# A change to a kernel

A Trainium2 kernel in Tile for eight cores. Each change is traced through the code before it is run; then its result is given, and at the end why.

## The inputs

From the reference program:

~~~python
D_MODEL = 2048
BATCH = 1
SEQ = 256
DEPTH = 2
N_A_LAYERS = DEPTH // 2
N_B_LAYERS = DEPTH - N_A_LAYERS
MLA_HEADS = 16
Q_LORA = 512
KV_LORA = 512
QK_NOPE = 128
QK_ROPE = 64
QK_HEAD = QK_NOPE + QK_ROPE
V_HEAD = 128
MLA_WIDTH = MLA_HEADS * V_HEAD
A_IN_COLS = Q_LORA + KV_LORA + QK_ROPE + MLA_WIDTH
ROPE_THETA = 10000.0
Q_BLOCK = 128
DIL_GROUPS = ((128, 1), (512, 4), (2048, 16))
N_GROUPS = 3
DIL_HEADS = 16
DIL_HEAD_DIM = 128
DIL_WIDTH = DIL_HEADS * DIL_HEAD_DIM
B_Q_COLS = N_GROUPS * DIL_WIDTH
B_IN_COLS = B_Q_COLS + DIL_WIDTH
KV_SHARED_COLS = 2 * N_GROUPS * DIL_WIDTH
LOOKBACK = 128
BAND_BLK = 128
ALIBI_MAX = 8.0
EPS = 1e-6
NEG_INF = -1e30
kernel_name = "yoco_mla_dilated_alibi_hybrid"
_drawn_inputs = setup_float32
def setup_float32(seed: int = 0) -> dict:
    key = jax.random.key(0)
    ks = jax.random.split(key, 20)
    f32 = jnp.float32
    def w(k, shape, fan_in):
        return jax.random.normal(k, shape, f32) * (fan_in ** -0.5)
    def gain(k, shape):
        return 1.0 + 0.02 * jax.random.normal(k, shape, f32)
    nA, nB = N_A_LAYERS, N_B_LAYERS
    return {
        "x": jax.random.normal(ks[0], (BATCH, SEQ, D_MODEL), f32),
        "a_ln": gain(ks[1], (nA, D_MODEL)),
        "a_w_in": w(ks[2], (nA, D_MODEL, A_IN_COLS), D_MODEL),
        "a_ln_q": gain(ks[3], (nA, Q_LORA)),
        "a_w_q_up": w(ks[4], (nA, Q_LORA, MLA_HEADS * QK_HEAD), Q_LORA),
        "a_ln_kv": gain(ks[5], (nA, KV_LORA)),
        "a_w_kv_up": w(ks[6], (nA, KV_LORA, MLA_HEADS * (QK_NOPE + V_HEAD)), KV_LORA),
        "a_q_norm": gain(ks[7], (nA, QK_HEAD)),
        "a_k_norm": gain(ks[8], (nA, QK_HEAD)),
        "a_w_o": w(ks[9], (nA, MLA_WIDTH, D_MODEL), MLA_WIDTH),
        "kv_ln": gain(ks[10], (D_MODEL,)),
        "kv_w": w(ks[11], (D_MODEL, KV_SHARED_COLS), D_MODEL),
        "kv_k_norm": gain(ks[12], (N_GROUPS, DIL_HEAD_DIM)),
        "b_ln": gain(ks[13], (nB, D_MODEL)),
        "b_w_in": w(ks[14], (nB, D_MODEL, B_IN_COLS), D_MODEL),
        "b_q_norm": gain(ks[15], (nB, N_GROUPS, DIL_HEAD_DIM)),
        "b_w_o": w(ks[16], (nB, DIL_WIDTH, D_MODEL), DIL_WIDTH),
    }
def setup_float32(seed=0):
    import zlib
    import numpy as np
    out = dict(_drawn_inputs(seed))
    spreads = {}
    factors = {'a_ln': 8.0,
     'a_ln_q': 8.0,
     'a_ln_kv': 8.0,
     'a_q_norm': 8.0,
     'a_k_norm': 8.0,
     'kv_ln': 8.0,
     'kv_k_norm': 8.0,
     'b_ln': 8.0,
     'b_q_norm': 8.0}
    for name, (base, spread) in spreads.items():
        noise = np.random.default_rng([zlib.crc32(name.encode()), seed]).standard_normal(out[name].shape)
        drawn = base * np.exp(spread * noise) if base else spread * noise
        out[name] = __import__('jax').numpy.asarray(drawn.astype(out[name].dtype))
    for name, factor in factors.items():
        out[name] = (out[name] * factor).astype(out[name].dtype)
    return out
def setup_inputs():
    return {k: jnp.asarray(v).astype(jnp.bfloat16) for k, v in setup_float32(0).items()}
~~~

## The kernel

This version passes the check below.

~~~python
import math
import ml_dtypes
import numpy as np
import concourse.bass as bass
from concourse import mybir
F32 = mybir.dt.float32
F16 = mybir.dt.float16
BF = mybir.dt.bfloat16
ACT = mybir.ActivationFunctionType
ALU = mybir.AluOpType
AX = mybir.AxisListType.X
GROUPS = [list(range(8))]
EPS = 1e-6
NB = 2
KT = 16
DILS = (1, 4, 16)
NEG = -1e30
DEPTH = 4
def input_shard_spec():
    return {}
def _tables():
    p = np.arange(128)
    ident = np.eye(128, dtype=np.float32)
    half = 32
    inv = (10000.0 ** (-np.arange(half, dtype=np.float32) / half)).astype(np.float32)
    rope = []
    for b in range(NB):
        ang = (p + 128 * b).astype(np.float32)[:, None] * inv[None, :]
        c, s = np.cos(ang), np.sin(ang)
        rope += [c, c, -s, s]
    rope = np.concatenate(rope, 1).astype(np.float32)
    i = (128 + p)[:, None]
    j = np.arange(256)[None, :]
    rel = i - j
    mask_a = np.where(rel >= 0, 0.0, NEG).astype(np.float32)
    slopes = 2.0 ** (-8.0 * np.arange(1, 17, dtype=np.float32) / 16.0)
    valid = [(rel >= 0) & (rel % d == 0) & (rel // d <= 128) for d in DILS]
    rope = np.concatenate([rope, np.broadcast_to(slopes[None, :], (128, 16))], 1).astype(np.float32)
    mb = np.concatenate([np.where(v, 0.0, NEG) for v in valid] + [-rel], 1).astype(ml_dtypes.bfloat16)
    cb = np.concatenate([ident, mask_a], 1).astype(ml_dtypes.bfloat16)
    return cb, rope, mb
def kernel(tc, ins, outs):
    nc = tc.nc
    out = outs[0]
    V, S, T, G = nc.vector, nc.scalar, nc.tensor, nc.gpsimd
    idb_np, cst_np, mb_np = _tables()
    idb_d = nc.inline_tensor(idb_np, name="c_identb")
    cst_d = nc.inline_tensor(cst_np, name="c_consts")
    mb_d = nc.inline_tensor(mb_np, name="c_mask")
    from contextlib import ExitStack
    with ExitStack() as es:
        wp = es.enter_context(tc.sbuf_pool(name="weights", bufs=1))
        ap = es.enter_context(tc.sbuf_pool(name="acts", bufs=1))
        sp = es.enter_context(tc.sbuf_pool(name="small", bufs=2))
        pt = es.enter_context(tc.psum_pool(name="ps_t", bufs=2))
        pm = es.enter_context(tc.psum_pool(name="ps_m", bufs=3))
        psc = es.enter_context(tc.psum_pool(name="ps_s", bufs=1))
        po = es.enter_context(tc.psum_pool(name="ps_o", bufs=1))
        pid = nc.sync.partition_id()
        pidp = nc.gpsimd.partition_id()
        es.enter_context(tc.manual_schedule(engines={mybir.EngineType.PE, mybir.EngineType.DVE, mybir.EngineType.Activation,
                                                     mybir.EngineType.Pool}))
        def A(shape, dt, name):
            return ap.tile(shape, dt, name=name)
        def W(shape, name, tag=None):
            return wp.tile(shape, BF, name=name, tag=tag or name)
        def tiny(n, name, dt=F32):
            return sp.tile([128, n], dt, name=name, tag=name)
        payc = [A([128, 256], BF, f"payc{b}") for b in range(NB)]
        evc = [A([128, 8, 256], BF, f"evc{b}") for b in range(NB)]
        payq = [A([128, 1], F32, f"payq{b}") for b in range(NB)]
        evq = [A([128, 8, 1], F32, f"evq{b}") for b in range(NB)]
        payo = [A([128, 2, 128], F16, f"payo{b}") for b in range(NB)]
        evo = [A([128, 8, 256], F16, f"evo{b}") for b in range(NB)]
        payh = [A([128, 2, 128], F16, f"payh{b}") for b in range(NB)]
        evh = [A([128, 8, 256], F16, f"evh{b}") for b in range(NB)]
        hks = [A([128, KT, 128], F16, f"hk{b}") for b in range(NB)]
        pays = [A([128, 1], F32, f"pays{b}") for b in range(NB)]
        evs = [A([128, 8, 1], F32, f"evs{b}") for b in range(NB)]
        payg = [A([128, 2, 128], F16, f"payg{b}") for b in range(NB)]
        evg = [evc[b][:].bitcast(F16) for b in range(NB)]
        payf = [A([128, 256], BF, f"payf{b}") for b in range(NB)]
        evf = [evo[b][:].bitcast(BF).rearrange("p r c -> p (r c)").rearrange("p (h r c) -> p h r c", h=2, r=8) for b in range(NB)]
        S.preload_act_table_set("natural_log_exp_and_others")
        shared = [t[:] for grp in (evc, evo, evh, evs, evq) for t in grp]
        cc = es.enter_context(tc.collective(replica_groups=GROUPS, shared_outs=shared, sems=24))
        sem_it = iter(cc.sems)
        def gather(ev, pay):
            sem = next(sem_it)
            inc = cc.remote_dma_broadcast_einops(ev, pay, remote_sem=sem, repeat="R p f -> S p R f")
            cc.wait_inc(sem, inc, acquire=[ev])
        x_d = ins["x"][0]
        vecA = A([16, 128], BF, "vecA")
        cb = A([128, 384], BF, "cb")
        nc.sync.dma_start(out=cb[:, 0:128], in_=idb_d[:, 0:128])
        nc.sync.dma_start(out=vecA[:], in_=ins["a_ln"][0].rearrange("(k p) -> k p", p=128))
        idb = cb[:, 0:128]
        mask_a = cb[:, 128:384]
        xt = ap.tile([128, NB, 2048], BF, name="xt", tag="xt")
        w_in = ins["a_w_in"][0].rearrange("(k p) c -> p k c", p=128)
        wc = W([128, KT, 128], "wc", "wc")
        wkv = W([128, 4, 512], "wkv")
        def ldx(b, h):
            nc.sync.dma_start(out=xt[:, b, 1024 * h:1024 * h + 1024], in_=x_d[b * 128:(b + 1) * 128, 1024 * h:1024 * h + 1024])
        ldx(0, 0)
        ldx(0, 1)
        for h in range(4):
            ks = slice(4 * h, 4 * h + 4)
            nc.sync.dma_start(out=wc[:, ks, :], in_=w_in[:, ks, bass.ds(pid * 128, 128)])
        vecC = A([8, 128], BF, "vecC")
        vec = A([38, 128], BF, "vec")
        nc.sync.dma_start(out=vecC[0:4, :], in_=ins["a_ln_q"][0].rearrange("(k p) -> k p", p=128))
        nc.sync.dma_start(out=vecC[4:8, :], in_=ins["a_ln_kv"][0].rearrange("(k p) -> k p", p=128))
        cst = A([128, 272], F32, "cst")
        gB = A([128, 2, 192], BF, "gB")
        ldx(1, 0)
        ldx(1, 1)
        chain = []
        def ld(dst, src, after=None):
            i = nc.sync.dma_start(out=dst, in_=src)
            if after is not None:
                tc.add_manual_dep(i.ins, after.ins.name, mybir.DependencyInfo(mybir.DependencyClass.Sync, mybir.DependencyReason.DATA))
            if len(chain) >= DEPTH:
                tc.add_manual_dep(i.ins, chain[-DEPTH].ins.name,
                                  mybir.DependencyInfo(mybir.DependencyClass.Sync, mybir.DependencyReason.DATA))
            chain.append(i)
        wp_ = W([128, KT, 64], "wp_")
        wg = W([128, KT, 256], "wg", "wg")
        wkv_d = ins["a_w_kv_up"][0].rearrange("(k p) c -> p k c", p=128)
        wq_d = ins["a_w_q_up"][0].rearrange("(k p) c -> p k c", p=128)
        for h in range(2):
            ks = slice(8 * h, 8 * h + 8)
            ld(wp_[:, ks, :], w_in[:, ks, 1024:1088])
        for h in range(2):
            ks = slice(2 * h, 2 * h + 2)
            ld(wkv[:, ks, :], wkv_d[:, ks, bass.ds(pid * 512, 512)])
        ld(cst[:], cst_d[:, :])
        nc.sync.dma_start(out=gB[:, 1, :], in_=ins["a_k_norm"][0:1, :].to_broadcast([128, 192]))
        wq = W([128, 4, 384], "wq")
        for h in range(2):
            ks = slice(2 * h, 2 * h + 2)
            ld(wq[:, ks], wq_d[:, ks, bass.ds(pid * 384, 384)])
        nc.sync.dma_start(out=gB[:, 0, :], in_=ins["a_q_norm"][0:1, :].to_broadcast([128, 192]))
        kv_d = ins["kv_w"].rearrange("(k p) (t c) -> p k t c", p=128, t=6)
        bin_d = ins["b_w_in"][0].rearrange("(k p) (t c) -> p k t c", p=128, t=4)
        sl = bass.ds(pid * 256, 256)
        def load_b(dst, src, after=(), small=()):
            for q in range(4):
                ks = slice(4 * q, 4 * q + 4)
                ld(dst[:, ks], src[:, ks], after[q] if q < len(after) else None)
                if q < len(small):
                    nc.sync.dma_start(out=small[q][0], in_=small[q][1])
        load_b(wg[:], w_in[:, :, bass.ds(pid * 256 + 1088, 256)],
               small=((mask_a, idb_d[:, 128:384]), (vec[0:16, :], ins["kv_ln"].rearrange("(k p) -> k p", p=128)),
                      (vec[16:32, :], ins["b_ln"][0].rearrange("(k p) -> k p", p=128)), (vec[32:35, :], ins["kv_k_norm"][:, :])))
        nc.sync.dma_start(out=vec[35:38, :], in_=ins["b_q_norm"][0])
        xs = A([128, NB, 256], BF, "xs")
        ld(xs[:], x_d.rearrange("(b p) c -> p b c", p=128)[:, :, bass.ds(pid * 256, 256)])
        wo = W([128, KT, 256], "wo", "wo")
        load_b(wo[:], ins["a_w_o"][0].rearrange("(k p) c -> p k c", p=128)[:, :, sl])
        id32 = A([128, 128], F32, "id32")
        V.tensor_copy(id32[:], idb)
        id16 = A([128, 128], F16, "id16")
        V.tensor_copy(id16[:], idb)
        id16q = A([128, 128], F16, "id16q")
        V.tensor_scalar(out=id16q[:], in0=idb, scalar1=0.25, scalar2=None, op0=ALU.mult)
        ones = A([128, 1], BF, "ones")
        V.memset(ones[:], 1.0)
        rope_c = [cst[:, 128 * b:128 * b + 64] for b in range(NB)]
        rope_s = [cst[:, 64 + 128 * b:128 + 128 * b] for b in range(NB)]
        gT = A([128, 62], F32, "gT")
        lnc = A([128, 1], F32, "lnc")
        slo = A([128, 2], F32, "slo")
        def rsqrt(dst, src, bias=0.0):
            t = sp.tile([128, 8], F32, name="lnt", tag="lnt")
            n = src.shape[-1]
            S.activation(t[:, 0:n], src, ACT.Ln, bias=bias)
            S.activation(dst, t[:, 0:n], ACT.Exp, scale=-0.5)
        class Silu:
            def __init__(self, gps, r, nr):
                self.gps, self.r = gps, r
                self.e = sp.tile([128, 256], F32, name="sil_e", tag="sil_e", bufs=1)
                S.activation(self.e[:], gps, ACT.Exp, scale=nr)
            def s2(self, V=V):
                V.tensor_scalar(out=self.e[:], in0=self.e[:], scalar1=1.0, scalar2=1e18, op0=ALU.add, op1=ALU.min)
            def s3a(self):
                S.activation(self.e[:], self.e[:], ACT.Ln)
            def s3b(self):
                S.activation(self.e[:], self.e[:], ACT.Exp, scale=-1.0)
            def s3(self):
                self.s3a()
                self.s3b()
            def s4(self):
                self.sg = sp.tile([128, 256], F16, name="sil_g", tag="sil_g")
                V.scalar_tensor_tensor(out=self.sg[:], in0=self.gps, scalar=self.r, in1=self.e[:], op0=ALU.mult, op1=ALU.mult)
        def silu_T(sg, dst):
            ps = pt.tile([128, 2, 128], F16, name="sil_p", tag="tp")
            for j in range(2):
                T.transpose(ps[:, j, :], sg[:, 128 * j:128 * j + 128], id16[:])
            S.copy(dst, ps[:])
        xT = ap.tile([128, KT, 256], BF, name="xT", tag="xT")
        wch = W([128, KT, 128], "wch", "wch")
        wcl = W([128, KT, 128], "wcl", "wcl")
        wph = W([128, KT, 64], "wph", "wc")
        zt = sp.tile([128, 768], F32, name="zt", tag="sbuf_s")
        zb = zt[:, 0:256].bitcast(BF)
        V.memset(zb, 0.0)
        sgA = A([128, NB, 2, 128], F16, "sgA")
        krope = A([128, NB, 64], F32, "krope")
        khi = A([128, 3, 256], BF, "khi")
        klo = A([128, 3, 256], BF, "klo")
        vA = A([128, NB, 2, 128], F16, "vA")
        xsT = A([128, 2, 256], F32, "xsT")
        e1s, rxs, ixs, spes, rxq, nrx = [], [], [], [], [], []
        for b in range(NB):
            e1s.append(A([128, 1], F32, f"e1_{b}"))
            rxs.append(A([128, 1], F32, f"rx_{b}"))
            ixs.append(A([128, 1], F32, f"ix_{b}"))
            nrx.append(A([128, 1], F32, f"nrx_{b}"))
            rxq.append(A([128, 1], F32, f"rxq_{b}"))
            spes.append(A([128, 1], F32, f"spe_{b}"))
        def ropef(dst, src, b, nh, V=V):
            c = rope_c[b].unsqueeze(1).to_broadcast([128, nh, 64])
            s0 = rope_s[b][:, 0:32].unsqueeze(1).to_broadcast([128, nh, 32])
            s1 = rope_s[b][:, 32:64].unsqueeze(1).to_broadcast([128, nh, 32])
            t1 = sp.tile([128, 2, 64], F32, name="rp1", tag="rp1")
            t2 = sp.tile([128, 2, 64], F32, name="rp2", tag="rp2")
            V.tensor_tensor(out=t1[:, 0:nh, :], in0=src, in1=c, op=ALU.mult)
            V.tensor_tensor(out=t2[:, 0:nh, 0:32], in0=src[:, :, 32:64], in1=s0, op=ALU.mult)
            V.tensor_tensor(out=t2[:, 0:nh, 32:64], in0=src[:, :, 0:32], in1=s1, op=ALU.mult)
            V.tensor_tensor(out=dst, in0=t1[:, 0:nh, :], in1=t2[:, 0:nh, :], op=ALU.add)
        def warm(n, z):
            wz = pm.tile([128, 512], F32, name="warm", tag="mm")
            for i in range(n):
                T.matmul(wz[:], z[:, 0:128], z, start=True, stop=True)
        gst = {}
        def split_wc(q):
            ks = list(range(4 * q, 4 * q + 4))
            if q < 3:
                k = ks.pop(0)
                pr = sp.tile([128, 128], F32, name="wcp", tag="kn", bufs=2)
                G.tensor_scalar(out=pr[:], in0=wc[:, k, :], scalar1=gT[:, k:k + 1], scalar2=1.0, op0=ALU.mult, op1=ALU.mult)
                G.tensor_copy(wch[:, k, :], pr[:])
                G.tensor_tensor(out=wcl[:, k, :], in0=pr[:], in1=wch[:, k, :], op=ALU.subtract)
            for k in ks:
                S.activation(wch[:, k, :], wc[:, k, :], ACT.Copy, scale=gT[:, k:k + 1])
                V.scalar_tensor_tensor(out=wcl[:, k, :], in0=wc[:, k, :], scalar=gT[:, k:k + 1],
                                       in1=wch[:, k, :], op0=ALU.mult, op1=ALU.subtract)
        prs = {}
        def wp_prod(h):
            ks = slice(8 * h, 8 * h + 8)
            pr = sp.tile([128, 768], F32, name="wpr", tag="sbuf_s")
            prs[h] = pr[:, 0:512].rearrange("p (k c) -> p k c", k=8)
            (G, V)[h].tensor_tensor(out=prs[h], in0=wp_[:, ks, :], in1=gT[:, ks].unsqueeze(2).to_broadcast([128, 8, 64]), op=ALU.mult)
        def wp_hi(h):
            S.copy(wph[:, 8 * h:8 * h + 8, :], prs[h])
        def wp_lo(h):
            ks = slice(8 * h, 8 * h + 8)
            V.tensor_tensor(out=wp_[:, ks, :], in0=prs[h], in1=wph[:, ks, :], op=ALU.subtract)
        gqk = A([128, 192], F32, "gqk")
        def gain_qk():
            G.tensor_tensor(out=gqk[:, 0:128], in0=gB[:, 0, 0:128], in1=gB[:, 1, 0:128], op=ALU.mult)
            G.tensor_copy(gqk[:, 128:192], gB[:, 0, 128:192])
        def vec_A():
            pv = po.tile([128, 16], BF, name="pvA", tag="o")
            T.transpose(pv[:], vecA[:], cb[0:16, 0:16])
            V.tensor_copy(gT[:, 0:16], pv[:])
        def vec_C():
            pv = po.tile([128, 8], BF, name="pvC", tag="o")
            T.transpose(pv[:], vecC[:], cb[0:8, 0:8])
            V.tensor_copy(gT[:, 48:56], pv[:])
        def vec_rest():
            pv = pt.tile([128, 38], BF, name="pv", tag="tp")
            T.transpose(pv[:], vec[:], cb[0:38, 0:38])
            V.tensor_copy(gT[:, 16:48], pv[:, 0:32])
            V.tensor_copy(gT[:, 56:62], pv[:, 32:38])
        def vec_own():
            nc.gpsimd.tensor_copy(lnc[:], gT[:, bass.ds(pidp + 48, 1)])
        def x_T(b, qs, act=()):
            tk = slice(128 * b, 128 * b + 128)
            for q in qs:
                ps = pt.tile([128, 4, 128], BF, name="xps", tag="tp")
                for i in range(4):
                    k = 4 * q + i
                    T.transpose(ps[:, i, :], xt[:, b, 128 * k:128 * k + 128], idb)
                if q in act:
                    S.copy(xT[:, 4 * q:4 * q + 4, tk], ps[:])
                else:
                    V.tensor_copy(xT[:, 4 * q:4 * q + 4, tk], ps[:])
        def x_T2(b):
            ps = psc.tile([128, 2, 1024], BF, name="xps2", tag="sc")
            for k in range(8):
                T.transpose(ps[:, 0, 128 * k:128 * k + 128], xt[:, b, 1024 + 128 * k:1152 + 128 * k], idb)
            gst["xps2"] = ps
        def x_T2b(b):
            V.tensor_copy(xT[:, 8:16, 128 * b:128 * b + 128], gst["xps2"][:, 0, :].rearrange("p (k t) -> p k t", k=8))
        def x_scale(b, ks):
            for k in ks:
                G.tensor_scalar(out=hks[b][:, k, :], in0=xT[:, k, 128 * b:128 * b + 128], scalar1=gT[:, k:k + 1], scalar2=1.0,
                                op0=ALU.mult, op1=ALU.mult)
        def a_stage1(b, qs=range(4)):
            tk = slice(128 * b, 128 * b + 128)
            if ("cps", b) not in gst:
                gst["cps", b] = pm.tile([128, 128], F32, name="cps", tag="mm")
            cps = gst["cps", b]
            for q in qs:
                for k in (4 * q + 1, 4 * q + 2, 4 * q + 3, 4 * q):
                    T.matmul(cps[:], wch[:, k, :], xT[:, k, tk], start=(k == 1), stop=False)
                    T.matmul(cps[:], wcl[:, k, :], xT[:, k, tk], start=False, stop=(k == 12))
        def a_stage1b(b):
            cps = gst["cps", b]
            V.tensor_scalar(out=payc[b][:, 0:128], in0=cps[:], scalar1=lnc[:], scalar2=None, op0=ALU.mult)
            V.scalar_tensor_tensor(out=payc[b][:, 128:256], in0=cps[:], scalar=lnc[:], in1=payc[b][:, 0:128],
                                   op0=ALU.mult, op1=ALU.subtract)
            if b == 0:
                gather(evc[b][:], payc[b][:])
            sq = sp.tile([128, 128], BF, name="csq", tag="csq", bufs=1)
            S.activation(sq[:], cps[:], ACT.Square)
            gst["sq", b] = sq
        def a_stage1c(b):
            ssp = po.tile([128, 1], F32, name="ssp", tag="o")
            T.matmul(ssp[:], gst["sq", b][:], ones[:], start=True, stop=True)
            V.tensor_copy(payq[b][:], ssp[:])
            gather(evq[b][:], payq[b][:])
        def x_sq(b, hs=range(3), dve=()):
            if ("ssx", b) not in gst:
                gst["ssx", b] = tiny(3, "ssx")
            ssx = gst["ssx", b]
            for h in hs:
                c0, c1 = 768 * h, min(2048, 768 * h + 768)
                junk = sp.tile([128, 768], BF, name="xsq", tag="P")
                if h in dve:
                    V.scalar_tensor_tensor(out=junk[:, 0:c1 - c0], in0=xt[:, b, c0:c1], scalar=1.0, in1=xt[:, b, c0:c1],
                                           op0=ALU.mult, op1=ALU.mult, accum_out=ssx[:, h:h + 1])
                else:
                    S.activation(junk[:, 0:c1 - c0], xt[:, b, c0:c1], ACT.Square, accum_out=ssx[:, h:h + 1])
        def x_stats(b):
            V.tensor_reduce(out=ixs[b][:], in_=gst["ssx", b][:], axis=AX, op=ALU.add)
            V.tensor_scalar(out=ixs[b][:], in0=ixs[b][:], scalar1=1.0 / 2048, scalar2=EPS, op0=ALU.mult, op1=ALU.add)
            V.tensor_scalar(out=e1s[b][:], in0=ixs[b][:], scalar1=EPS, scalar2=None, op0=ALU.mult)
            rsqrt(rxs[b][:], ixs[b][:])
        def x_stats2(b):
            V.tensor_scalar(out=nrx[b][:], in0=rxs[b][:], scalar1=-1.0, scalar2=None, op0=ALU.mult)
            V.tensor_scalar(out=rxq[b][:], in0=rxs[b][:], scalar1=192 ** -0.5, scalar2=None, op0=ALU.mult)
        def a_kpe(b, ks=range(KT)):
            tk = slice(128 * b, 128 * b + 128)
            if ks[0] == 0:
                gst["kps", b] = pm.tile([128, 64], F32, name="kps", tag="mm")
            kps = gst["kps", b]
            for k in ks:
                T.matmul(kps[:], xT[:, k, tk], wph[:, k, :], start=(k == 0), stop=False)
                T.matmul(kps[:], xT[:, k, tk], wp_[:, k, :], start=False, stop=(k == KT - 1))
        def a_kpe2a(b):
            kps = gst["kps", b]
            junk2 = sp.tile([128, 64], BF, name="pesq", tag="pesq", bufs=1)
            S.activation(junk2[:], kps[:], ACT.Square, scale=rxq[b][:], accum_out=spes[b][:])
        def a_kpe2b(b):
            kps = gst["kps", b]
            kg = sp.tile([128, 1, 64], F32, name="kg", tag="kg")
            V.scalar_tensor_tensor(out=kg[:, 0, :], in0=kps[:], scalar=rxs[b][:], in1=gB[:, 1, 128:192], op0=ALU.mult, op1=ALU.mult)
            ropef(krope[:, b:b + 1, :], kg[:], b, 1, (V, G)[b])
        def a_kpe2(b):
            a_kpe2b(b)
            a_kpe2a(b)
        def a_gate(b, qs=range(4)):
            tk = slice(128 * b, 128 * b + 128)
            if qs[0] == 0:
                gst["gps", b] = pm.tile([128, 256], F32, name="gps", tag="mm")
            gps = gst["gps", b]
            for q in qs:
                for k in range(4 * q, 4 * q + 4):
                    T.matmul(gps[:], hks[b][:, k, :], wg[:, k, :], start=(k == 0), stop=(k == KT - 1))
        def a_silu(b):
            return Silu(gst["gps", b][:], rxs[b][:], nrx[b][:])
        def a_gate_T(b, sil):
            tk = slice(128 * b, 128 * b + 128)
            silu_T(sil.sg, sgA[:, b])
        def a_xs_T(b):
            tk = slice(128 * b, 128 * b + 128)
            ps = pt.tile([128, 2, 128], BF, name="xsp", tag="tp")
            for j in range(2):
                T.transpose(ps[:, j, :], xs[:, b, 128 * j:128 * j + 128], idb)
            V.tensor_scalar(out=xsT[:, :, tk], in0=ps[:], scalar1=1.0 / 16, scalar2=None, op0=ALU.mult)
        class Soft:
            def __init__(self, parts, n):
                self.n, self.ms, self.ss, self.dens = n, [], [], []
                for ps, scale, bia in parts:
                    s = sp.tile([128, 768], F32, name="sbuf_s", tag="sbuf_s")
                    dst = s[:, 0:n].rearrange("p (g k) -> p g k", g=ps.shape[1]) if len(ps.shape) == 3 else s[:, 0:n]
                    m = tiny(1, "mx")
                    V.tensor_tensor_reduce(out=dst, in0=ps, in1=bia, scale=scale, scalar=-3e38, op0=ALU.add, op1=ALU.max, accum_out=m[:])
                    V.tensor_scalar(out=m[:], in0=m[:], scalar1=-1.0, scalar2=None, op0=ALU.mult)
                    self.ms.append(m)
                    self.ss.append(s)
            def exp(self, i=0):
                n = self.n
                for s, m in ((self.ss[i], self.ms[i]),):
                    den = tiny(1, "den")
                    P = sp.tile([128, 768], F16, name="P", tag="P")
                    S.activation(P[:, 0:n], s[:, 0:n], ACT.Exp, bias=m[:], accum_out=den[:])
                    self.dens.append((P, den))
            def fin(self, i=0):
                if i == 0:
                    self.res = []
                for P, den in (self.dens[i],):
                    V.reciprocal(den[:], den[:])
                    dg = sp.tile([128, 128], F16, name="dg", tag="dg")
                    V.tensor_scalar(out=dg[:], in0=id16[:], scalar1=den[:], scalar2=None, op0=ALU.mult)
                    self.res.append((P, dg))
                return self.res
        def p_transpose(P, dg, n, act=False):
            PT = sp.tile([128, 768], F16, name="PT", tag="PT")
            nt = n // 128
            step = 3 if nt == 6 else 4
            for s0 in range(0, nt, step):
                s1 = min(nt, s0 + step)
                pp = pt.tile([128, 512], F32, name="ptp", tag="tp")
                for s in range(s0, s1):
                    T.matmul(pp[:, 128 * (s - s0):128 * (s - s0) + 128], P[:, 128 * s:128 * s + 128], dg[:],
                             start=True, stop=True)
                if s0 == 0 and not act:
                    V.tensor_copy(PT[:, 128 * s0:128 * s1], pp[:, 0:128 * (s1 - s0)])
                else:
                    S.copy(PT[:, 128 * s0:128 * s1], pp[:, 0:128 * (s1 - s0)])
            return PT
        def pv_mul(PTs, n, vtile, sg, dst, part=None, ev=None):
            nt = n // 128
            if part != 1:
                gst["ops"] = po.tile([128, 2, 128], F32, name="ops", tag="o")
            o = gst["ops"]
            cut = nt - nt // 3 if part is not None else nt
            js = [(j, s) for j in range(2) for s in (range(cut, nt) if part == 1 else range(cut))]
            if nt == 6:
                js = [(j, s) for j, s in js if s < 5] + [(j, s) for j, s in js if s == 5]
            for j, s in js:
                T.matmul(o[:, j, :], vtile(s, j), PTs[j][:, 128 * s:128 * s + 128], start=(s == 0 and j == 0), stop=(s == nt - 1),
                         skip_group_check=True)
            for j in range(2):
                if ev is not None and part != 0:
                    gst["pay"] = V.scalar_tensor_tensor(out=dst[:, j, :], in0=o[:, j, :], scalar=1.0 / 64, in1=sg[:, j, :],
                                                        op0=ALU.mult, op1=ALU.mult)
            if part == 0:
                return
            if ev is not None:
                for j in range(2):
                    gather(ev[:, :, 128 * j:128 * j + 128], dst[:, j, :])
                return
            gst["pay"] = V.scalar_tensor_tensor(out=dst, in0=o[:], scalar=1.0 / 64, in1=sg, op0=ALU.mult, op1=ALU.mult)
        class A2:
            def __init__(self, b):
                self.b = b
                self.nk = 128 * (b + 1)
                self.R = tiny(8, "R")
                self.sst = tiny(4, "sst")
            def kv(self):
                b = self.b
                if b == 0:
                    self.kvps = kvps = pm.tile([128, 2, 256], F32, name="kvps", tag="mm")
                else:
                    kv2 = psc.tile([128, 2, 512], F32, name="kvps", tag="sc")
                    self.kvps = kvps = kv2[:, 0, :].rearrange("p (j c) -> p j c", j=2)
                for i in range(4):
                    T.matmul(kvps[:, :, :], evc[b][:, 4 + i, 0:128], wkv[:, i, :], start=(i == 0), stop=False, skip_group_check=True)
                    T.matmul(kvps[:, :, 0:128], evc[b][:, 4 + i, 128:256], wkv[:, i, :].rearrange("p (j c) -> p j c", j=2)[:, :, 0:128],
                             start=False, stop=(i == 3), skip_group_check=True)
            def pre(self):
                b = self.b
                red = tiny(2, "red")
                V.tensor_reduce(out=red[:], in_=evq[b][:].rearrange("p (t r) o -> p t (r o)", t=2), axis=AX, op=ALU.add)
                self.it = it = tiny(2, "it")
                V.tensor_scalar(out=it[:], in0=red[:], scalar1=1.0 / 512, scalar2=e1s[b][:], op0=ALU.mult, op1=ALU.add)
                self.tq = tiny(1, "tq")
                V.tensor_scalar(out=self.tq[:], in0=it[:, 0:1], scalar1=192 * EPS, scalar2=None, op0=ALU.mult)
                self.rkv = rkv = tiny(1, "rkv")
                rsqrt(rkv[:], it[:, 1:2])
            def wk(self):
                self.w = w = tiny(1, "w")
                V.tensor_scalar(out=w[:], in0=spes[self.b][:], scalar1=EPS, scalar2=self.it[:, 1:2], op0=ALU.add, op1=ALU.mult)
            def ksq(self):
                jq = sp.tile([128, 192], BF, name="jq", tag="jq", bufs=1)
                for j in range(2):
                    S.activation(jq[:, 0:128], self.kvps[:, j, 0:128], ACT.Square, scale=192 ** -0.5, accum_out=self.sst[:, 2 + j:3 + j])
            def kvpost(self):
                b = self.b
                it, rkv, kvps = self.it, self.rkv, self.kvps
                R, sst = self.R, self.sst
                rsqrt(R[:, 2:4], sst[:, 2:4], self.w[:])
                self.kn = kn = sp.tile([128, 2, 128], F32, name="kn", tag="kn")
                self.kpe = kpe = sp.tile([128, 2, 64], F32, name="kpe", tag="kpe")
                V.tensor_scalar(out=R[:, 4:6], in0=R[:, 2:4], scalar1=it[:, 1:2], scalar2=rkv[:], op0=ALU.mult, op1=ALU.mult)
                for j in range(2):
                    S.activation(kn[:, j, :], kvps[:, j, 0:128], ACT.Copy, scale=R[:, 2 + j:3 + j])
            def kpost(self):
                b, R, kpe = self.b, self.R, self.kpe
                for j in range(2):
                    V.tensor_scalar(out=kpe[:, j, :], in0=krope[:, b, :], scalar1=R[:, 4 + j:5 + j], scalar2=None, op0=ALU.mult)
            def vpost(self):
                S.activation(vA[:, self.b], self.kvps[:, :, 128:256], ACT.Copy, scale=self.rkv[:])
            def q(self):
                b = self.b
                self.qps = qps = pm.tile([128, 2, 192], F32, name="qps", tag="mm")
                for i in range(4):
                    for hl in range(2):
                        T.matmul(qps[:], evc[b][:, i, 128 * hl:128 * hl + 128], wq[:, i, :],
                                 start=(i == 0 and hl == 0), stop=(i == 3 and hl == 1))
            def qpost(self):
                b, qps = self.b, self.qps
                self.qg = qg = sp.tile([128, 2, 192], F32, name="qg", tag="qg", bufs=1)
                V.tensor_tensor(out=qg[:], in0=qps[:], in1=gqk[:].unsqueeze(1).to_broadcast([128, 2, 192]), op=ALU.mult)
                self.qpe = qpe = sp.tile([128, 2, 64], F32, name="qpe", tag="qpe", bufs=1)
                ropef(qpe[:], qg[:, :, 128:192], b, 2)
            def rq(self):
                jq = sp.tile([128, 192], BF, name="jq", tag="jq", bufs=1)
                for j in range(2):
                    S.activation(jq[:], self.qps[:, j, :], ACT.Square, accum_out=self.sst[:, j:j + 1])
            def rq2(self):
                rsqrt(self.R[:, 0:2], self.sst[:, 0:2], self.tq[:])
            def tsplit(self, n0, n1, pe, hi, lo):
                ps = pt.tile([128, 3, 128], F32, name="qkp", tag="tp")
                T.transpose(ps[:, 0, :], n0, id32[:])
                T.transpose(ps[:, 1, :], n1, id32[:])
                T.transpose(ps[:, 2, :], pe[:].rearrange("p a b -> p (a b)"), id32[:])
                S.copy(hi, ps[:])
                V.tensor_tensor(out=lo, in0=ps[:], in1=hi, op=ALU.subtract)
            def tk(self):
                tk = slice(128 * self.b, 128 * self.b + 128)
                self.tsplit(self.kn[:, 0, :], self.kn[:, 1, :], self.kpe, khi[:, :, tk], klo[:, :, tk])
            def tq_(self):
                self.qhi = sp.tile([128, 3, 128], BF, name="qhi", tag="qhi", bufs=1)
                self.qlo = sp.tile([128, 3, 128], BF, name="qlo", tag="qlo", bufs=1)
                self.tsplit(self.qg[:, 0, 0:128], self.qg[:, 1, 0:128], self.qpe, self.qhi[:], self.qlo[:])
            def scores(self):
                nk, R = self.nk, self.R
                qhi, qlo = self.qhi, self.qlo
                sc2 = psc.tile([128, 2, 512], F32, name="scA", tag="sc")
                for qa, ka, st in ((qhi, khi, True), (qhi, klo, False), (qlo, khi, False)):
                    for j in range(2):
                        T.matmul(sc2[:, j, 0:nk], qa[:, j, :], ka[:, j, 0:nk], start=st, stop=False)
                for j in range(2):
                    ps_ = slice(64 * j, 64 * j + 64)
                    for qa, ka, sp_ in ((qhi, khi, False), (qhi, klo, False), (qlo, khi, True)):
                        T.matmul(sc2[:, j, 0:nk], qa[ps_, 2, :], ka[ps_, 2, 0:nk], start=False, stop=sp_)
                self.sc2 = sc2
            def soft(self):
                nk, R, sc2 = self.nk, self.R, self.sc2
                return Soft([(sc2[:, j, 0:nk], R[:, j:j + 1], mask_a[:, 256 - nk:256]) for j in range(2)], nk)
        def a_pv(b, PTs):
            pv_mul(PTs, 128 * (b + 1), lambda q, j: vA[:, q, j, :], sgA[:, b], payo[b][:], ev=evo[b] if b == 0 else None)
            if b == 1:
                gather(evo[b][:], payo[b][:].rearrange("p a b -> p (a b)"))
        def a_stage3(b):
            tk = slice(128 * b, 128 * b + 128)
            def mul(dst, cb, ks):
                for k in ks:
                    T.matmul(dst, wo[:, k, 128 * cb:128 * cb + 128], evo[b][:, k // 2, 128 * (k % 2):128 * (k % 2) + 128],
                             start=(k == 0), stop=(k == KT - 1))
            def post(dst, src, x):
                gst["pay"] = V.scalar_tensor_tensor(out=dst, in0=src, scalar=4.0, in1=x, op0=ALU.mult, op1=ALU.add)
            hp = pm.tile([128, 2, 128], F32, name="hp", tag="mm")
            hps = (po.tile([128, 128], F32, name="hp0", tag="o"), hp[:, 1, :])
            for cb in range(2 if b == 0 else 0):
                mul(hps[cb][:], cb, range(0, KT, 2))
            for cb in range(2):
                mul(hps[cb][:], cb, range(1, KT, 2) if b == 0 else range(KT))
                post(payh[b][:, cb, :], hps[cb][:], xsT[:, cb, tk])
                gather(evh[b][:, :, 128 * cb:128 * cb + 128], payh[b][:, cb, :])
        def a_stage3b(b):
            sq = sp.tile([128, 2, 128], BF, name="hsq", tag="hsq", bufs=1)
            S.activation(sq[:], payh[b][:], ACT.Square)
            gst["hsq", b] = sq
        def a_stage3c(b):
            sq = gst["hsq", b]
            ssp = po.tile([128, 1], F32, name="hss", tag="o")
            for cb in range(2):
                T.matmul(ssp[:], sq[:, cb, :], ones[:], start=(cb == 0), stop=(cb == 1))
            V.tensor_copy(pays[b][:], ssp[:])
            gather(evs[b][:], pays[b][:])
        hbs = [evh[b][:].rearrange("p r (c t) -> p (r c) t", c=2) for b in range(NB)]
        hres = A([128, NB, 2, 128], F16, "hres")
        def hscale(b, act=(), ks=range(KT)):
            for j in range(2 if ks[0] == 0 else 0):
                G.tensor_copy(hres[:, b, j:j + 1, :], hbs[b][:, bass.ds(pidp + 8 * j, 1), :])
            for k in ks:
                if k in act:
                    S.activation(hks[b][:, k, :], hbs[b][:, k, :], ACT.Copy, scale=gT[:, 16 + k:17 + k])
                else:
                    V.tensor_scalar(out=hks[b][:, k, :], in0=hbs[b][:, k, :], scalar1=gT[:, 16 + k:17 + k], scalar2=None, op0=ALU.mult)
                G.tensor_scalar(out=hbs[b][:, k, :], in0=hbs[b][:, k, :], scalar1=gT[:, 32 + k:33 + k], scalar2=1.0, op0=ALU.mult, op1=ALU.mult)
        kTb = A([128, 6, 256], F16, "kTb")
        vB = A([128, NB, 3, 2, 128], F16, "vB")
        sgB = A([128, NB, 2, 128], F16, "sgB")
        EVOD = [*range(0, KT, 2), *range(1, KT, 2)]
        class BBlock:
            def __init__(self, b):
                self.b = b
                self.tk = slice(128 * b, 128 * b + 128)
                self.nk = 128 * (b + 1)
                self.hk = hks[b]
                self.hb = hbs[b]
                self.qTb = sp.tile([128, 6, 128], F16, name="qTb", tag="qTb")
            def stats(self):
                b = self.b
                mh = tiny(1, "mh")
                V.tensor_reduce(out=mh[:], in_=evs[b][:].rearrange("p r o -> p (r o)"), axis=AX, op=ALU.add)
                V.tensor_scalar(out=mh[:], in0=mh[:], scalar1=1.0 / 2048, scalar2=EPS / 256, op0=ALU.mult, op1=ALU.add)
                self.e2 = tiny(1, "e2")
                V.tensor_scalar(out=self.e2[:], in0=mh[:], scalar1=EPS, scalar2=None, op0=ALU.mult)
                self.e2k = tiny(1, "e2k")
                V.tensor_scalar(out=self.e2k[:], in0=mh[:], scalar1=128 * EPS, scalar2=None, op0=ALU.mult)
                self.r16 = tiny(1, "r16")
                rsqrt(self.r16[:], mh[:])
                self.nr16 = tiny(1, "nr16")
                V.tensor_scalar(out=self.nr16[:], in0=self.r16[:], scalar1=-1.0, scalar2=None, op0=ALU.mult)
            def half(self, ps, c0, lhs, rhs, ks=range(KT)):
                w = rhs(0).free_size()
                for k in ks:
                    T.matmul(ps[:, c0:c0 + w], lhs[:, k, :], rhs(k), start=(k == 0), stop=(k == KT - 1))
            def bank(self):
                return pm.tile([128, 512], F32, name="bps", tag="mm")
            def norm(self, ps, items, nrm=None, c0=0):
                n = len(items)
                ss = tiny(4, "bss")
                jb = sp.tile([128, 128], BF, name="jb", tag="jb", bufs=1)
                for i, (isq, t) in enumerate(items):
                    S.activation(jb[:], ps[:, 128 * i:128 * i + 128], ACT.Square, scale=128 ** -0.5 if isq else 1.0,
                                 accum_out=ss[:, i:i + 1])
                nkk = sum(1 for q, _ in items if not q)
                rr = tiny(4, "brr")
                if nkk:
                    rsqrt(rr[:, 0:nkk], ss[:, 0:nkk], self.e2k[:])
                if nkk < n:
                    rsqrt(rr[:, nkk:n], ss[:, nkk:n], self.e2[:])
                if nrm is None:
                    nrm = sp.tile([128, 512], F16, name="nrm", tag="nrm")
                for i in range(n):
                    V.tensor_scalar(out=nrm[:, c0 + 128 * i:c0 + 128 * i + 128], in0=ps[:, 128 * i:128 * i + 128],
                                    scalar1=rr[:, i:i + 1], scalar2=None, op0=ALU.mult)
                return nrm
            def norm_T(self, nrm, items):
                n = len(items)
                tp = pt.tile([128, 4, 128], F16, name="btp", tag="tp")
                for i in range(n):
                    T.transpose(tp[:, i, :], nrm[:, 128 * i:128 * i + 128], id16[:])
                for i in range(0, n, 2):
                    isq, t = items[i]
                    dst = self.qTb[:, t:t + 2, :] if isq else kTb[:, t:t + 2, self.tk]
                    gcol = (59 if isq else 56) + t // 2
                    S.activation(dst, tp[:, i:i + 2, :], ACT.Copy, scale=gT[:, gcol:gcol + 1])
            IT = ([(False, 0), (False, 1), (False, 2), (False, 3)],
                  [(False, 4), (False, 5), (True, 0), (True, 1)],
                  [(True, 2), (True, 3), (True, 4), (True, 5)])
            def m0(self, g):
                if g == 0:
                    self.p0 = self.bank()
                self.half(self.p0, 256 * g, self.hk, lambda k: wk[:, k, g, :], EVOD if self.b == 0 else range(KT))
            def m1(self, g=None, ks=range(KT)):
                if g != 1:
                    if ks[0] == 0:
                        self.p1 = self.bank()
                    self.half(self.p1, 0, self.hk, lambda k: wk[:, k, 2, :], ks)
                if g != 0:
                    self.half(self.p1, 256, self.hb, lambda k: wqb[:, k, 0, :])
            def m2(self, g, ks=range(KT)):
                if g == 0 and ks[0] == 0:
                    self.p2 = self.bank()
                self.half(self.p2, 256 * g, self.hb, lambda k: wqb[:, k, 1 + g, :], ks)
            def n(self, i):
                setattr(self, f"n{i}", self.norm(getattr(self, f"p{i}"), self.IT[i]))
            def n2a(self):
                self.n2 = self.norm(self.p2, self.IT[2][0:2])
            def n2b(self):
                self.norm(self.p2[:, 256:512], self.IT[2][2:4], self.n2, 256)
            def t(self, i):
                self.norm_T(getattr(self, f"n{i}"), self.IT[i])
            def m3a(self):
                self.p3 = self.bank()
                self.half(self.p3, 0, self.hb, lambda k: wgb[:, k, :])
            def sil(self):
                b = self.b
                self.si = Silu(self.p3[:, 0:256], self.r16[:], self.nr16[:])
            def t3(self):
                silu_T(self.si.sg, sgB[:, self.b])
            def m4(self, g, ks=range(KT)):
                if g != 1 and ks[0] == 0:
                    self.p4 = self.bank()
                self.half(self.p4, 256 if g == 1 else 0, self.hk,
                          (lambda k: wv0[:, k, :]) if g == 0 else (lambda k: wv12[:, k, g - 1, :]), ks)
            def v4(self, g):
                g0 = 0 if g == 1 else g
                if g == 2 and self.b == 1:
                    gst["vB2"] = vB2 = sp.tile([128, 256], F16, name="vB2", tag="sil_g")
                    S.activation(vB2[:], self.p4[:, 0:256], ACT.Copy, scale=self.r16[:])
                    return
                S.activation(vB[:, self.b, g0:g + 1].rearrange("p g j d -> p (g j d)"), self.p4[:, 0:256 * (g + 1 - g0)],
                             ACT.Copy, scale=self.r16[:])
            def scores(self, j):
                nk = self.nk
                sc = psc.tile([128, 1024], F32, name="scB", tag="sc")
                for g in range(3):
                    T.matmul(sc[:, nk * g:nk * g + nk], self.qTb[:, 2 * g + j, :], kTb[:, 2 * g + j, 0:nk], start=True, stop=True)
                self.sc = (sc[:, 0:3 * nk].rearrange("p (g k) -> p g k", g=3), 1.0, bias[:, j, :, 256 - nk:256])
            def soft(self):
                return Soft([self.sc], 3 * self.nk)
            def ptr(self, so):
                return p_transpose(so.res[0][0], so.res[0][1], 3 * self.nk)
            def pvm(self, PTs, part=None):
                b, nt = self.b, self.b + 1
                pv_mul(PTs, 3 * self.nk, lambda q, j: gst["vB2"][:, 128 * j:128 * j + 128] if q == 5 else vB[:, q % nt, q // nt, j, :], sgB[:, b], payg[b][:], part, ev=evg[b] if b == 1 else None)
            def send(self):
                if self.b == 0:
                    gather(evg[self.b], payg[self.b][:].rearrange("p a b -> p (a b)"))
            def proj(self):
                b = self.b
                def mul(yp, cs, ks):
                    for k in ks:
                        mm = T.matmul(yp, evg[b][:, k // 2, 128 * (k % 2):128 * (k % 2) + 128], wo2[:, k, cs],
                                      start=(k == 0), stop=False, skip_group_check=True)
                    return mm
                def res(yp, cb):
                    T.matmul(yp, hres[:, b, cb, :], id16q[:], start=False, stop=True, skip_group_check=True)
                cs = [slice(128 * c, 128 * c + 128) for c in range(2)]
                yps = [None, None]
                def bank(c):
                    yps[c] = pm.tile([128, 128], F32, name="yp", tag="mm")
                def post(c):
                    res(yps[c][:], c)
                    gst["payf"] = S.activation(payf[b][:, cs[c]], yps[c][:], ACT.Copy, scale=64.0)
                    gather(evf[b][:, c], payf[b][:, cs[c]])
                if b == 0:
                    for c in range(2):
                        bank(c)
                        mul(yps[c][:], cs[c], range(KT))
                        post(c)
                else:
                    for c in range(2):
                        bank(c)
                        mul(yps[c][:], cs[c], range(0, KT, 2))
                    for c in range(2):
                        mul(yps[c][:], cs[c], range(1, KT, 2))
                        post(c)
                for bb, c in ((0, 0),) if b == 0 else ((0, 1), (1, 0), (1, 1)):
                    st = nc.sync.dma_start(out=out[0, 128 * bb:128 * bb + 128, 1024 * c:1024 * c + 1024], in_=evf[bb][:, c].rearrange("p r c -> p (r c)"))
                    if bb == 0 and c == 1:
                        tc.add_manual_dep(st.ins, gst["payf"].ins.name, mybir.DependencyInfo(mybir.DependencyClass.Sync, mybir.DependencyReason.DATA))
        def bias_build():
            G.tensor_copy(slo[:], cst[:, bass.ds(pidp * 2 + 256, 2)])
            for j in range(2):
                G.tensor_scalar(out=bias[:, j, 0, :], in0=msk[:, 3, :], scalar1=slo[:, j:j + 1], scalar2=1.0, op0=ALU.mult, op1=ALU.mult)
                for g in (1, 2, 0):
                    G.tensor_tensor(out=bias[:, j, g, :], in0=bias[:, j, 0, :], in1=msk[:, g, :], op=ALU.add)
        vec_A()
        warm(1, zb)
        x_T(0, (0, 1, 2, 3))
        warm(3, zb)
        for q in range(4):
            split_wc(q)
        a_stage1(0, (0, 1, 2))
        vec_C()
        vec_own()
        wp_prod(0)
        a_stage1(0, (3,))
        x_sq(0, (0, 2))
        a_stage1b(0)
        wp_prod(1)
        a_stage1c(0)
        wp_hi(0)
        wp_hi(1)
        wp_lo(0)
        x_sq(0, (1,))
        wp_lo(1)
        x_T(1, (0,))
        x_T(1, (1,), act=(1,))
        x_T2(1)
        x_scale(0, range(12))
        x_stats(0)
        x_stats2(0)
        a_kpe(0)
        a0, a1 = A2(0), A2(1)
        a_kpe2a(0)
        a0.pre()
        a0.wk()
        a_kpe2b(0)
        gain_qk()
        x_scale(0, range(12, 16))
        a0.kv()
        a0.ksq()
        a0.q()
        x_T2b(1)
        a0.kvpost()
        a0.kpost()
        a0.vpost()
        a0.qpost()
        a0.tk()
        x_scale(1, range(16))
        a_gate(0, (0, 1))
        a0.tq_()
        a0.rq()
        a0.rq2()
        a_gate(0, (2, 3))
        si0 = a_silu(0)
        a0.scores()
        so0 = a0.soft()
        si0.s2()
        a_stage1(1)
        so0.exp(0)
        so0.exp(1)
        si0.s3a()
        si0.s3b()
        so0.fin(0)
        so0.fin(1)
        PT0 = p_transpose(so0.res[0][0], so0.res[0][1], 128)
        a_kpe(1, range(8))
        PT1 = p_transpose(so0.res[1][0], so0.res[1][1], 128, act=True)
        a_kpe(1, range(8, 12))
        si0.s4()
        a_gate_T(0, si0)
        a_pv(0, [PT0, PT1])
        a_stage1b(1)
        wk = W([128, KT, 3, 256], "wk")
        wqb = W([128, KT, 3, 256], "wqb")
        load_b(wk[:, :, 0, :], kv_d[:, :, 0, sl], (None, None, None, gst["pay"]))
        gather(evc[1][:], payc[1][:])
        a_kpe(1, range(12, 16))
        a_xs_T(0)
        vec_rest()
        a_gate(1, (0, 1, 2))
        x_sq(1)
        a_stage1c(1)
        a_gate(1, (3,))
        x_stats(1)
        a_stage3(0)
        x_stats2(1)
        a_kpe2(1)
        load_b(wk[:, :, 1, :], kv_d[:, :, 1, sl], (gst["pay"],))
        load_b(wk[:, :, 2, :], kv_d[:, :, 2, sl])
        for g in range(3):
            load_b(wqb[:, :, g, :], bin_d[:, :, g, sl])
        msk = W([128, 4, 256], "msk", "wcl")
        ld(msk[:], mb_d[:, :].rearrange("p (g k) -> p g k", g=4))
        bias = ap.tile([128, 2, 3, 256], F32, name="bias", tag="xt")
        si1 = a_silu(1)
        a1.pre()
        a1.kv()
        B0 = BBlock(0)
        hscale(0, act=(4, 10, 3, 9, 15), ks=EVOD)
        B0.m0(0)
        a_stage3b(0)
        a_stage3c(0)
        a1.wk()
        si1.s2()
        si1.s3()
        si1.s4()
        a1.q()
        B0.m0(1)
        a1.ksq()
        a1.kvpost()
        a1.kpost()
        a1.vpost()
        a1.qpost()
        a1.tk()
        B0.m1(0, range(8))
        a1.rq()
        a1.tq_()
        a1.rq2()
        a_gate_T(1, si1)
        B0.m1(0, range(8, 16))
        a_xs_T(1)
        a1.scores()
        B0.stats()
        so1 = a1.soft()
        B0.m1(1)
        so1.exp(0)
        so1.exp(1)
        so1.fin(0)
        so1.fin(1)
        PT0 = p_transpose(so1.res[0][0], so1.res[0][1], 256)
        PT1 = p_transpose(so1.res[1][0], so1.res[1][1], 256)
        a_pv(1, [PT0, PT1])
        B0.n(0)
        pm.tile([128, 512], F32, name="skip", tag="mm")
        B0.m2(0)
        wgb = W([128, KT, 256], "wgb", "wg")
        load_b(wgb[:, :, :], bin_d[:, :, 3, sl], (gst["pay"],))
        B0.n(1)
        B0.t(0)
        B0.m2(1)
        a_stage3(1)
        wv0 = ap.tile([128, KT, 256], BF, name="wv0", tag="xT")
        load_b(wv0[:, :, :], kv_d[:, :, 3, sl], (gst["pay"],))
        wv12 = W([128, KT, 2, 256], "wv12")
        for g in range(2):
            load_b(wv12[:, :, g, :], kv_d[:, :, 4 + g, sl])
        wo2 = W([128, KT, 256], "wo2", "wo")
        for h in range(2):
            load_b(wo2[:, :, 128 * h:128 * h + 128],
                   ins["b_w_o"][0].rearrange("(k p) c -> p k c", p=128)[:, :, bass.ds(pid * 128 + 1024 * h, 128)])
        bias_build()
        B0.n(2)
        B0.m3a()
        hscale(1, act=(3, 6, 9, 12, 15))
        B0.t(1)
        B0.t(2)
        B0.sil()
        B0.si.s2()
        B0.si.s3()
        B1 = BBlock(1)
        B1.m0(0)
        a_stage3b(1)
        B0.si.s4()
        B1.m0(1)
        a_stage3c(1)
        B0.scores(0)
        s00 = B0.soft()
        s00.exp()
        B0.m4(0)
        B0.scores(1)
        B0.t3()
        s00.fin()
        s01 = B0.soft()
        s01.exp()
        s01.fin()
        B1.stats()
        B0.m4(1)
        B0.v4(1)
        PT0 = B0.ptr(s00)
        B1.n(0)
        B1.m1(0)
        PT1 = B0.ptr(s01)
        B0.m4(2)
        B0.v4(2)
        B1.t(0)
        B1.m1(1)
        B0.pvm([PT0, PT1])
        B0.send()
        B1.n(1)
        B1.m2(0)
        B1.m2(1)
        B1.n(2)
        B1.t(1)
        B1.m3a()
        B1.sil()
        B1.m4(0, range(8))
        B1.t(2)
        B1.si.s2()
        B1.si.s3()
        B1.m4(0, range(8, 16))
        B1.scores(0)
        s10 = B1.soft()
        s10.exp()
        B1.si.s4()
        B1.m4(1, range(8))
        B1.scores(1)
        s11 = B1.soft()
        B1.m4(1, range(8, 16))
        B1.t3()
        s10.fin()
        s11.exp()
        B1.v4(1)
        s11.fin()
        B1.m4(2, range(8))
        PT0 = B1.ptr(s10)
        B1.m4(2, range(8, 16))
        PT1 = B1.ptr(s11)
        B1.v4(2)
        B1.pvm([PT0, PT1])
        B0.proj()
        B1.proj()
~~~

## The check

Each version is built for the chip and then run in the instruction-level simulator with its race detector on. The run must end, and the outputs must be finite and agree with the reference within bounds. A version can fail by a data race, a semaphore race, a deadlock, NaN or inf, wrong values, a read of memory that it has not written, or a refusal by the build. The simulator fills memory that was never written with NaN and refuses most reads of bytes that still belong to an earlier tile. Tile gives a tile its slot at its first write; tiles of one tag take their slots in the order in which the code first writes them, while other ready work may be reordered; a deadlock over slots is found when the kernel is built.

## Change 1, to the kernel above

~~~diff
--- before.py
+++ after.py
@@ -955,12 +955,13 @@
         B1.t3()
         s10.fin()
         s11.exp()
-        B1.v4(1)
         s11.fin()
         B1.m4(2, range(8))
         PT0 = B1.ptr(s10)
-        B1.m4(2, range(8, 16))
+        B1.v4(1)
+        B1.m4(2, range(8, 14))
         PT1 = B1.ptr(s11)
+        B1.m4(2, range(14, 16))
         B1.v4(2)
         B1.pvm([PT0, PT1])
         B0.proj()
~~~

### Trace

1. The diff has one hunk, in the tail of block 1.
 - `B1.v4(1)` leaves its place between `s11.exp()` and `s11.fin()`. It is a ScalarE copy from `self.p4` (PSUM, tag "mm") into `vB[:, 1, 0:2]`.
 - It is put back after `B1.m4(2, range(8))` and `PT0 = B1.ptr(s10)`.
 - `B1.m4(2, range(8, 16))` becomes `range(8, 14)` before `PT1 = B1.ptr(s11)` and `range(14, 16)` after it. These are matmuls from `hks[1]` and `wv12` into `self.p4`.
 - No semaphore, collective or shape changes.

2. Does the k split keep the accumulation whole? `half` runs `start=(k == 0), stop=(k == KT - 1)`, with KT = 16. The trips are k = 0..7, then 8..13, then 14, 15. Only k = 0 starts and only k = 15 stops. Each k occurs once. In `m4` the bank test is `if g != 1 and ks[0] == 0`; ks[0] is 8 and 14 for the later parts, so neither opens a new bank. The interposed `p_transpose` matmuls of `ptr(s11)` write tiles of `pt`, tag "tp", which is a different pool, so their start flags cannot clear bits of the "mm" bank. The split is sound in itself.

3. Which tile does `self.p4` name at each call? Following the Python in order:
 - `B1.m4(0, range(8))`: g = 0, ks[0] = 0, so `self.p4 = self.bank()`; call it X, [128, 512] F32, 2048 bytes per partition, one bank. Columns 0:256 receive k = 0..7, then k = 8..15 from the next call.
 - `B1.m4(1, range(8))` and `B1.m4(1, range(8, 16))`: g = 1, no new bank, so columns 256:512 of X are filled.
 - `B1.m4(2, range(8))`: g = 2, so `g != 1`, and ks[0] = 0, so `self.p4 = self.bank()` again; call it Y. `self.half(self.p4, 256 if g == 1 else 0, ...)` gives c0 = 0, so k = 0..7 go to columns 0:256 of Y.

 From that call on, the name X is gone from `self`.

4. What does the moved `B1.v4(1)` read? With g = 1, `g0 = 0`. The branch `g == 2 and self.b == 1` is not taken. The call is `S.activation(vB[:, self.b, g0:g + 1]..., self.p4[:, 0:256 * (g + 1 - g0)], ...)`, so the source is `self.p4[:, 0:512]`, and `self.p4` is now Y. Before the change this line preceded `m4(2, range(8))` and read X. The attribute is looked up when the method runs, so no saved handle keeps X.

5. Who wrote Y[:, 256:512] before this read? Y's writers are `m4(2, ...)` alone, all with c0 = 0 and w = 256, hence columns 0:256. The split parts also stay in 0:256. No line ever writes columns 256:512 of Y. PSUM slots of "mm" are three, and the [128, 512] tiles run p1, p2, p3, X, Y in block 1; Y likely takes the slot where p2 lay, whose columns 256:512 were filled by `B1.m2(1)`. So 1024 bytes per partition of the read still belong to an earlier tile. By the PSUM page of the Trainium skill, a `first_mm` matmul clears bits over the bank but leaves unwritten data in place, so the old numbers would physically remain; the simulator refuses such a read.

6. Could the scheduler move the read so that it sees something else? Y's upper half has no writer on any schedule, so order does not matter. Columns 0:256 of Y hold only the k = 0..7 partial sum at that point, or the dependency makes k = 8..13 follow the read. Were the read allowed, `vB[:, 1, 0]` would receive a partial group-2 V and `vB[:, 1, 1]` old `p2` queries, which is a wrong-value fault behind the first.

7. Does the move make a slot cycle? X is now read by nobody, so it frees after its last matmul. Y's first write needs p2 released, whose readers `n2` precede. ScalarE runs the PT0 copy, `v4(1)`, the PT1 copy and `v4(2)`; `v4(1)` waits for PE's k = 0..7, issued earlier, and PE's k = 8..13 waits for `v4(1)`. The chain goes one way; no cycle appears. Legality is unchanged: ScalarE may read PSUM and write F16 into SBUF.

8. `B1.v4(2)` reads Y[:, 0:256] after k = 15, into `vB2`; its source is complete.

9. Weighing: the fault of steps 4 and 5 is certain on every schedule and comes before the wrong values of step 6 can reach `pvm`. The forecast is a refused read of bytes the new bank's tile never wrote.

Verdict before the run: it reads memory that it has not written, or goes out of bounds (chance of passing: 2 in 100).

### Result

The version read memory that it had not written, or went out of bounds.

~~~text
concourse.bass_interp.WorkerFailure: Worker process crashed during simulation: 1 (exit code 1), 2 (exit code 1), 3 (exit code 1), 4 (exit code 1), 5 (exit code 1), 6 (exit code 1), 7 (exit code 1), 8 (exit code 1)
Worker 1 raised RuntimeError: Attempt to read data for psum tensor bps_1716 (id: 73) accessed memory that's potentially conflicting with
- bps_1565 (line 619, id: 65)
(The other workers' errors are in this exception's `raised`, and on stderr.)
~~~

## Trying a fix

Steps 3 to 5 found this fault. `bps_1716` (id 73) is likely the bank that `m4(2, range(8))` opens, read by the moved `v4(1)`; `bps_1565` (id 65, line 619) is the earlier tile, likely `p2`. `v4(1)` needs the older bank kept by name.

~~~diff
--- before.py
+++ after.py
@@ -684,4 +684,6 @@
                 if g != 1 and ks[0] == 0:
                     self.p4 = self.bank()
+                if g == 1:
+                    self.p4v = self.p4
                 self.half(self.p4, 256 if g == 1 else 0, self.hk,
                           (lambda k: wv0[:, k, :]) if g == 0 else (lambda k: wv12[:, k, g - 1, :]), ks)
@@ -692,5 +694,5 @@
                     S.activation(vB2[:], self.p4[:, 0:256], ACT.Copy, scale=self.r16[:])
                     return
-                S.activation(vB[:, self.b, g0:g + 1].rearrange("p g j d -> p (g j d)"), self.p4[:, 0:256 * (g + 1 - g0)],
+                S.activation(vB[:, self.b, g0:g + 1].rearrange("p g j d -> p (g j d)"), (self.p4v if g == 1 else self.p4)[:, 0:256 * (g + 1 - g0)],
                              ACT.Copy, scale=self.r16[:])
             def scores(self, j):
~~~

`v4(1)` now reads the bank whose columns 0:512 `m4(0)` and `m4(1)` filled, at its new place. The new risk is a longer life for that bank: it and the `m4(2)` bank take two of three "mm" slots, and the third serves the first `yp`. The second `yp` waits for `v4(1)`, issued earlier on ScalarE, so no cycle forms. Block 0 keeps its order. A pass is very likely. Chance of passing: 95 in 100.

The patched version passed the check.

The run confirms that reading the saved name cures the fault; the patched version was not run on a chip. The change stays whole: `B1.v4(1)` keeps its late place and the `m4(2)` splits stay. No order is added beyond the data's own. What it gives up is that the older "mm" bank stays held until the late copy. That `bps_1565` is `p2` remains likely; no run names it. The code shows no further place to mend: block 0's `v4(1)` already preceded its rebinding.

## Why change 1 failed

The deciding rule comes from the code and the refused read: an attribute is looked up when the method runs, and the bytes of a new tile that nothing has written still count as an earlier tile's. Before the change, `B1.v4(1)` ran ahead of the rebinding in `B1.m4(2, range(8))`, and that order alone protected it. A chip would be harmed too (not run): `vB[:, 1, 0:2]` would take a partial group 2 sum and stale data.

The trace in hindsight. Steps 3 to 5 decided it and hold: the rebinding, the width of the read and the missing writer. Step 5's choice of `p2` agrees with the message, but the message alone does not prove it. Step 6's wrong values never had a run of their own, since the read was refused first; in the patched version both halves come from the older bank. Step 2 agrees with the pass, which kept the k split. Step 7 argues from a version in which `v4(1)` reads Y and nobody reads X; the patch changes both, so its pass does not test that step.

To carry over. When a call that reads a tile through an object attribute is moved past another call, check whether that call rebinds the attribute, and compare the columns then read with the columns the new tile's writers cover.
